# A change to a kernel

A Trainium2 kernel in Tile. Each change is traced through the code before it is run; then its result is given, and at the end why.

## The inputs

From the reference program:

~~~python
D_MODEL = 1024
BATCH = 1
SEQ = 512
DEPTH = 1
N_HEADS = 8
N_KV_HEADS = 2
HEAD_DIM = 64
GQA_GROUP = N_HEADS // N_KV_HEADS
ATTN_DIM = N_HEADS * HEAD_DIM
KV_DIM = N_KV_HEADS * HEAD_DIM
WINDOW = 128
ATTN_BLOCK = 128
ROT_DIM = HEAD_DIM // 4
ROPE_THETA = 500000.0
CONV_DIM = D_MODEL // 2
CONV_WIDTH = 3
SPLIT_SIZES = (ATTN_DIM, KV_DIM, KV_DIM, CONV_DIM, CONV_DIM, CONV_DIM, D_MODEL, D_MODEL)
PROJ_WIDTH = sum(SPLIT_SIZES)
SPLIT_POINTS = tuple(int(v) for v in np.cumsum(SPLIT_SIZES)[:-1])
N_GROUPS = 4
EXPERTS_PER_GROUP = 8
N_EXPERTS = N_GROUPS * EXPERTS_PER_GROUP
TOP_K = 2
D_FF_EXPERT = D_MODEL // 4
MOE_BLOCK = 128
NORM_EPS = 1e-6
MASK_VALUE = -1e30
DEPTH_2 = 2
ROPE_DIM = HEAD_DIM // 4
Q_BLOCK = 128
D_FF = 4 * D_MODEL
A_HEADS = 8
A_NOPE = HEAD_DIM - ROPE_DIM
A_KV_RANK = 256
IDX_HEADS = 8
IDX_DIM = 64
TOPK_MAX = 256
B_HEADS = 8
C_HEADS = 16
C_KV_GROUPS = 2
C_HPG = C_HEADS // C_KV_GROUPS
CMP_LEN = 32
CMP_STRIDE = 16
CMP_HIDDEN = 2 * HEAD_DIM
def setup_inputs(seed=0):
    out = dict(first_inputs(seed))
    for name, value in second_inputs(seed + 1).items():
        if name != "x":
            out[name + "_2"] = value
    return out
def setup_inputs(seed=0):
    import zlib
    import numpy as np
    out = dict(_drawn_inputs(seed))
    spreads = {}
    factors = {'q_norm_g': 6.533,
     'k_norm_g': 6.849,
     'attn_sink': 8.0,
     'b_router_group': 7.468,
     'b_router_expert': 4.617,
     'attn_norm_2': 3.842,
     'a_kv_norm_2': 8.0,
     'a_kidx_norm_2': 6.146,
     'c_b_gate_2': 18.426,
     'c_pe_k_2': 134.875,
     'c_pe_v_2': 188.552,
     'final_norm_2': 22.824,
     'mlp_norm_2': 4.717}
    for name, (base, spread) in spreads.items():
        noise = np.random.default_rng([zlib.crc32(name.encode()), seed]).standard_normal(out[name].shape)
        drawn = base * np.exp(spread * noise) if base else spread * noise
        out[name] = __import__('jax').numpy.asarray(drawn.astype(out[name].dtype))
    for name, factor in factors.items():
        out[name] = (out[name] * factor).astype(out[name].dtype)
    return out
~~~

## The kernel

This version passes the check below. Parts that the changes do not touch are left out, as marked.

~~~python
import math
from collections import deque
from contextlib import ExitStack, nullcontext
import numpy as np
import concourse.bass as bass
import concourse.tile as tile
from concourse import mybir
from concourse._compat import with_exitstack
from concourse.masks import make_identity
F32 = mybir.dt.float32
F32R = mybir.dt.float32r
BF = mybir.dt.bfloat16
I32 = mybir.dt.int32
AF = mybir.ActivationFunctionType
OP = mybir.AluOpType
AX = mybir.AxisListType
T = 512
NT = 4
D = 1024
EPS = 1e-6
NEG = -1e30
ROPE_THETA = 500000.0
CAP = 48
M = 64 + CAP
HM = 72
NE = 32
# ... lines 27 to 32 left out
def flat(ap):
    return ap.rearrange("p a b -> p (a b)")
def bc_rows(src, n, rep=128):
    return bass.AP(tensor=src.tensor, offset=src.offset, ap=[[0, rep], [1, n]])
class Weights:
# ... lines 38 to 45 left out
        self.look = 4
        self.cuts = 2
        self.engines = None
    def add(self, key, shape, parts, whole=False):
# ... lines 50 to 99 left out
    def ahead(self):
        cut, dma = self.cuts, self.look
        n, r, f = self.limit or len(self.units), self.reserve, self.k.freeq
        def ready():
            return sum(u[3] is not True for u in self.units[self.n_take:self.n_cut])
        while self.n_cut < n and ready() < cut and len(f) >= r + 2 + (self.n_cut == self.n_dma):
            self.split()
        r += 2 * max(0, cut - ready())
        while self.n_dma < min(self.n_take + dma, n) and len(f) >= r + 1:
            self.dma()
# ... lines 110 to 120 left out
class Kern:
    def __init__(self, ctx, tc, I, out, dbg):
# ... lines 123 to 125 left out
        self.cst = ep(tc.tile_pool(name="cst", bufs=1))
        self.big = ep(tc.tile_pool(name="big", bufs=1))
        self.wk = ep(tc.tile_pool(name="wk", bufs=2))
        self.psum = ep(tc.tile_pool(name="psum", bufs=1, space=bass.MemoryType.PSUM))
        self.dram = ep(tc.tile_pool(name="dram", bufs=1, space=bass.MemoryType.DRAM))
# ... lines 131 to 134 left out
        self.W = Weights(self)
# ... lines 136 to 148 left out
    def bank(self, shape=(128, 512), dtype=F32):
        i = self.freeb.popleft()
        t = self.psum.tile(list(shape), dtype, tag=f"b{i}", name="ps")
        self.tag[id(t)] = (i, t)
        return t
    def free(self, *bs):
        for b in bs:
            i, _ = self.tag.pop(id(b))
            self.freeb.append(i)
    def need(self, n):
        self.W.reserve = n
# ... lines 160 to 172 left out
    def mm3(self, ps, ah, al, bh, bl, first, last):
        mm = self.nc.tensor.matmul
        mm(ps, ah, bh, start=first, stop=False)
        mm(ps, ah, bl, start=False, stop=False)
        mm(ps, al, bh, start=False, stop=last)
# ... lines 178 to 181 left out
    def tm_gen(self, key, xT, nk, n, evac, nu=None):
        banks = [self.bank() for _ in range(NT)]
# ... lines 184 to 234 left out
    def fm(self, keys, xT, nf, evac, pump=0, mix=None):
        n = 0
        for full in self.fm_gen(keys, xT, nf, evac):
# ... lines 238 to 240 left out
            elif mix and n < 6 and full is not None:
                next(mix)
                n += 1
    def fm_gen(self, keys, xT, nf, evac):
# ... lines 245 to 247 left out
        banks = [self.bank() for f in range(n)]
        c = 0
        def part(f, c0, c1):
            hl, s, b = hls[f // nf], slice(f % nf * 128, f % nf * 128 + 128), banks[f]
# ... lines 252 to 255 left out
        if len(keys) > 1:
            c = T // 2
            for f in range(n):
                yield from part(f, 0, c)
        for f in range(n):
            yield from part(f, c, T)
            evac(f, banks[f])
            self.free(banks[f])
# ... lines 264 to 266 left out
    def transposes(self, srcs, rows, evac):
        b = self.bank()
        for i, s in enumerate(srcs):
            self.nc.tensor.transpose(b[0:rows, i * 128:(i + 1) * 128], s, self.idf)
# ... lines 271 to 278 left out
    def norm_scale(self, src):
        st = self.wk.tile([128, 4], F32, name="nst", bufs=4)
        junk = self.wk.tile([128, D], BF, name="junk", tag="a2", bufs=8)
        self.nc.scalar.activation(junk, src, AF.Square, accum_out=st[:, 0:1])
        self.rsqrt(st[:, 2:3], st[:, 0:1], D, st[:, 1:2], st[:, 3:4])
        return st[:, 2:3]
    def rsqrt(self, dst, ss, n, a, b):
        v = self.nc.vector
        v.tensor_scalar(a, ss, 1.0 / n, EPS, op0=OP.mult, op1=OP.add)
        v.tensor_scalar(dst.bitcast(I32), a.bitcast(I32), -0.5, 1597463007.0, op0=OP.mult, op1=OP.add)
        v.tensor_scalar(a, a, -0.5, None, op0=OP.mult)
        for _ in range(3):
# ... lines 291 to 296 left out
    def gain(self, src, queue=None):
        g = self.wk.tile([128, D], F32, name="gB", bufs=1)
        (queue or self.nc.gpsimd).dma_start(g, bc_rows(src, D))
        return g
    def norm_T(self, gB, pool=True):
# ... lines 302 to 304 left out
        def step(t):
            xn = self.wk.tile([128, D], F32, name="xn", tag="a4", bufs=3)
            self.norm_rows(self.xr(t), gB, xn, pool)
            self.split_T(t, xn, hs, ls)
        return [(hs[k // 4][:, k % 4, :], ls[k // 4][:, k % 4, :]) for k in range(8)], step
    def norm_halves(self, gB, use):
        nc, wk, D2 = self.nc, self.wk, D // 2
        held = {}
        def square(x, dst):
            junk = wk.tile([128, D], BF, name="junk", tag="a2", bufs=8)
            nc.scalar.activation(junk[:, 0:D2], x, AF.Square, accum_out=dst)
        def pre(t, h):
            s = slice(h * D2, (h + 1) * D2)
            xn = wk.tile([128, D], F32, name="xn", tag="a4", bufs=3)
            st = wk.tile([128, 4], F32, name="nst", bufs=4)
            held[t] = xn, st
            square(self.xr(t)[:, s], st[:, 0:1])
            nc.vector.tensor_scalar(st[:, 1:2], st[:, 0:1], -0.5 / D, -0.5 * EPS, op0=OP.mult, op1=OP.add)
            nc.vector.tensor_tensor(xn[:, s], self.xr(t)[:, s], gB[:, s], op=OP.mult)
        def post(t, h):
            s, o = slice(h * D2, (h + 1) * D2), slice((1 - h) * D2, (2 - h) * D2)
            xn, st = held.pop(t)
            v, x = nc.vector, self.xr(t)
            p, b, a, r = [st[:, i:i + 1] for i in range(4)]
            square(x[:, o], p)
            v.scalar_tensor_tensor(a, p, -0.5 / D, b, op0=OP.mult, op1=OP.add)
            v.tensor_scalar(r.bitcast(I32), a.bitcast(I32), -0.5, 519526879.0, op0=OP.mult, op1=OP.add)
# ... lines 332 to 335 left out
            nc.scalar.activation(xn[:, s], xn[:, s], AF.Copy, scale=r)
# ... lines 337 to 344 left out
    def split_T(self, t, src, hs, ls):
        nc = self.nc
        for half in range(len(hs)):
            b = self.bank()
            for i in range(4):
                k = half * 4 + i
                nc.tensor.transpose(b[:, i * 128:(i + 1) * 128], src[:, k * 128:(k + 1) * 128], self.idf)
            bv = b.rearrange("p (k t) -> p k t", k=4)
            s = slice(t * 128, (t + 1) * 128)
            nc.scalar.copy(hs[half][:, :, s], bv)
            nc.vector.tensor_tensor(ls[half][:, :, s], bv, hs[half][:, :, s].bitcast(F32), op=OP.subtract)
            self.free(b)
    def xr(self, t):
        return self.x[t // 2][:, t % 2]
    def get_x(self, src, queue=None):
        self.x = [self.q([128, 2, D], F32, "x") for _ in range(2)]
        for t in range(NT):
            (queue or self.nc.scalar).dma_start(self.xr(t), src[t * 128:(t + 1) * 128])
    def park_x(self):
        for t in range(NT):
            self.nc.scalar.dma_start(self.xd[t * 128:(t + 1) * 128], self.xr(t))
        self.put(*self.x)
    def park_row(self, t):
        self.nc.scalar.dma_start(self.xd[t * 128:(t + 1) * 128], self.xr(t))
# ... lines 369 to 375 stand in the diff
        for t in tiles:
            x = v[:, t]
            c = self.rt[:, t, None, 0:16].to_broadcast([128, nh, 16])
            s1 = self.rt[:, t, None, 16:24].to_broadcast([128, nh, 8])
            s2 = self.rt[:, t, None, 24:32].to_broadcast([128, nh, 8])
            a = self.wk.tile([128, nh, 16], F32, name="ropa", tag="a1", bufs=3)
            b = self.wk.tile([128, nh, 16], F32, name="ropb", tag="a1", bufs=3)
            nc.vector.tensor_mul(a[:, :, 0:8], x[:, :, 8:16], s1)
# ... lines 384 to 386 left out
    def head_norm(self, v, n, nh, gB, scale=None):
        nc = self.nc
        st = self.wk.tile([128, 4, NT * nh], F32, name="hst", bufs=1)
        for t in range(NT):
            sq = self.wk.tile([128, nh * n], F32, name="hsq", tag="a2", bufs=8)
            sv = sq.rearrange("p (h n) -> p h n", h=nh)
            nc.vector.tensor_mul(sv, v[:, t], v[:, t])
            nc.vector.tensor_reduce(st[:, 0, t * nh:(t + 1) * nh], sv, axis=AX.X, op=OP.add)
        self.rsqrt(st[:, 2], st[:, 0], n, st[:, 1], st[:, 3])
        if scale is not None:
            nc.vector.tensor_scalar(st[:, 2], st[:, 2], scale, None, op0=OP.mult)
        for t in range(NT):
            x = v[:, t]
            nc.vector.tensor_mul(x, x, st[:, 2, t * nh:(t + 1) * nh, None].to_broadcast([128, nh, n]))
            nc.vector.tensor_mul(x, x, gB[:, None, :].to_broadcast([128, nh, n]))
    def prep_q(self, v, heads, q1):
        nc = self.nc
        for i, h in enumerate(heads):
            src = self.wk.tile([128, NT, 128], F32, name="qsrc", tag="a2", bufs=8)
# ... lines 406 to 408 left out
            def evac(b):
                nc.scalar.copy(q1[:, i, :], b)
            self.transposes([src[:, t, :] for t in range(NT)], 128, evac)
    def prep_k(self, v, heads, k1, k2):
        nc = self.nc
        for i, h in enumerate(heads):
            src = self.wk.tile([128, NT, 2, 64], F32, name="qsrc", tag="a2", bufs=8)
            lo = self.wk.tile([128, NT, 2, 64], F32, name="ksrc", tag="a2", bufs=8)
            x = v[:, :, h, None, :].to_broadcast([128, NT, 2, 64])
            nc.vector.tensor_copy(src.bitcast(F32R), x)
            nc.vector.tensor_tensor(lo, x, src, op=OP.subtract)
            self.transposes([flat(src[:, t]) for t in range(NT)], 128,
                            lambda b: nc.scalar.copy(k1[:, i, :], b))
            self.transposes([flat(lo[:, t]) for t in range(NT)], 128,
                            lambda b: nc.vector.tensor_copy(k2[:, i, :], b))
    def attend(self, items, pump=1, tail=None):
        for k, _ in enumerate(self.attending(items)):
            if k % pump == 0:
                self.pump(1)
            if tail and k >= 3 * len(items):
                for _ in range(2):
                    next(tail, None)
    def attending(self, items, depth=4):
        nc, wk = self.nc, self.wk
# ... lines 433 to 441 left out
        def tiles(s, g):
            a, i = items[s]
            c = 0
            for t in a.sg[g]:
                k0, k1 = a.keys(t)
                n = (k1 - k0) * 128
                yield t, k0, k1, slice(c, c + n)
                c += n
        def scores(s, g):
            a, i = items[s]
            while a.q1 is None:
                self.pump(1)
            kv = a.kv(i)
            b = S[s, g] = self.bank()
            for t, k0, k1, c in tiles(s, g):
                ts, ks = slice(t * 128, (t + 1) * 128), slice(k0 * 128, k1 * 128)
                masks = a.masks(t)
                nc.tensor.matmul(b[:, c], a.q1[:, i, ts], a.k1[:, kv, ks], start=True, stop=False)
                q2 = a.q1 if a.q2 is None else a.q2
# ... lines 461 to 464 left out
        def peak(s, g):
# ... lines 466 to 468 left out
            for t, _, _, c in tiles(s, g):
                nm = sm[s][:, 0, t:t + 1]
                if a.sink is None:
                    nc.vector.tensor_reduce(nm, S[s, g][:, c], axis=AX.X, op=OP.max, negate=True)
                else:
                    nc.vector.tensor_reduce(nm, S[s, g][:, c], axis=AX.X, op=OP.max)
                    nc.vector.tensor_scalar(nm, nm, a.sink[:, i:i + 1], -1.0, op0=OP.max, op1=OP.mult)
        def exps(s, g):
            a, i = items[s]
            if g == 0:
                P[s] = wk.tile([128, 1280], F32, name="P", tag="a4", bufs=3)
            b, m = S.pop((s, g)), sm[s]
            for t, _, _, c in tiles(s, g):
                p = cols(a, t)
                nc.scalar.activation(P[s][:, p:p + c.stop - c.start], b[:, c], AF.Exp, bias=m[:, 0, t:t + 1],
                                     accum_out=m[:, 1, t:t + 1])
                if a.sink is not None:
                    nc.scalar.activation(m[:, 2, t:t + 1], a.sink[:, i:i + 1], AF.Exp, bias=m[:, 0, t:t + 1])
            self.free(b)
        def shares(s, g):
# ... lines 489 to 491 left out
            u = slice(min(u), max(u) + 1, max(1, max(u) - min(u)))
            if a.sink is not None:
                nc.vector.tensor_tensor(m[:, 1, u], m[:, 1, u], m[:, 2, u], op=OP.add)
            nc.vector.reciprocal(m[:, 3, u], m[:, 1, u])
            for t, _, _, c in tiles(s, g):
# ... lines 497 to 499 left out
                nc.gpsimd.tensor_scalar(x, x, r, 1.0 if a.gate is None else a.gate[:, t, i:i + 1],
                                        op0=OP.mult, op1=OP.mult)
        def turn(s, g):
            a, i = items[s]
            b, c = self.bank(), 0
# ... lines 505 to 509 left out
            for j in a.pg[g]:
                t0, t1 = a.queries(j)
                js.append((j, t0, t1, c))
                for t in range(t0, t1):
                    p = cols(a, t) + (j - a.keys(t)[0]) * 128
                    nc.tensor.transpose(b[:, c:c + 128], P[s][:, p:p + 128], self.idf)
# ... lines 516 to 623 left out
class Trunk(Kern):
    def plan(self):
        I, W = self.I, self.W
# ... lines 627 to 691 left out
        W = self.W
# ... lines 693 to 701 left out
    def consts(self):
        nc, I, c = self.nc, self.I, self.cst
        self.W.reserve = 13
        self.xd = self.dram.tile([T + CAP, D], F32, name="xd")
        self.hd = self.dram.tile([T, D], F32, name="hd")
# ... lines 707 to 710 left out
        self.idf = c.tile([128, 128], F32, name="idf")
# ... lines 712 to 722 left out
        self.before = tri("before", BF, 1.0, 0.0, 1, -1)
# ... lines 724 to 726 left out
        self.onesb = c.tile([128, 128], BF, name="onesb")
        nc.vector.memset(self.onesb, 1.0)
    def consts2(self):
# ... lines 730 to 743 left out
        self.br = c.tile([128, 36], F32, name="br")
        nc.gpsimd.dma_start(self.br[:, 0:4], bc_rows(I["b_router_group"], 4))
        nc.gpsimd.dma_start(self.br[:, 4:36], bc_rows(I["b_router_expert"], 32))
        self.wr = c.tile([128, 8, 36], F32, name="wr")
# ... lines 748 to 750 left out
        for i, (st, base) in enumerate(((1, 0), (T, -CAP))):
# ... lines 752 to 765 left out
        self.even = c.tile([128, 2], F32, name="even")
# ... lines 767 to 775 left out
    def mixer1(self):
# ... lines 777 to 783 left out
        kt_ = self.wk.tile([128, NT, 2, 64], F32, name="k", tag="a2", bufs=8)
        v, vv = self.q([128, NT, 2, 64], F32, "v"), self.q([128, NT, 1, 128], F32R, "vv")
        self.tm("q", xT, 4, 512, lambda t, b: nc.vector.tensor_copy(flat(qt[:, t]), b))
        def kv_evac(t, b):
            nc.vector.tensor_copy(kt_[:, t], b[:, 0:128].rearrange("p (h c) -> p h c", h=2))
            bv = b[:, 128:256].rearrange("p (h c) -> p h c", h=2)
            nc.scalar.copy(v[:, t], bv[:, 0:1].to_broadcast([128, 2, 64]))
            nc.scalar.copy(vv[:, t, :, 0:64], bv[:, 1:2])
# ... lines 792 to 796 left out
        def prep():
# ... lines 798 to 802 left out
            self.head_norm(qt, 64, 8, self.qg, scale=0.125)
# ... lines 804 to 808 left out
        self.bg.append(prep())
        ch, cl = self.q([128, 4, T], F32R, "cTh"), self.q([128, 4, T], F32R, "cTl")
        cu = self.q([128, 4, T], F32, "cu")
        self.W.reserve = 3
        cx, up = cu[:, 0:2], cu[:, 2:4]
        cw = self.wk.tile([4, T], F32, name="cwr", tag="a2", bufs=8)
# ... lines 815 to 817 left out
        b = self.bank()
        for f in range(4):
            nc.tensor.transpose(b[:, f * 4:f * 4 + 4], cw[:, f * 128:(f + 1) * 128], self.idf[0:4, 0:4])
        nc.vector.tensor_copy(flat(self.cw), b[:, 0:16])
        self.free(b)
        for u in range(2):
            self.fm(f"cx{u}", xT, 2, lambda f, b: nc.scalar.copy(cx[:, f], b), pump=1)
            self.fm(f"cc{u}", xT, 2, lambda f, b: nc.vector.tensor_mul(up[:, f], b, cx[:, f]), pump=1)
            def cb_evac(f, b):
                g = u * 2 + f
                cv = self.wk.tile([128, T], F32, name="cv", tag="a2", bufs=8)
                w = self.cw[:, g]
                nc.vector.tensor_scalar(cv, up[:, f], w[:, 1:2], w[:, 3:4], op0=OP.mult, op1=OP.add)
                for z, (d, x) in ((0, (slice(1, T), slice(0, T - 1))), (2, (slice(0, T - 1), slice(1, T)))):
# ... lines 832 to 834 left out
                nc.scalar.copy(ch[:, g], cv)
# ... lines 836 to 839 left out
        self.W.reserve = 7
# ... lines 841 to 852 left out
        self.bg.append(prep2())
# ... lines 854 to 856 left out
        def ga():
            sg[0].append(self.q([128, 4, T], F32, "sg"))
# ... lines 859 to 862 left out
        self.W.reserve = 5
        self.dump("attn", oh.bitcast(F32))
        next(ga0, None)
        for z in (0, 1, 1):
            sg[z].append(self.q([128, 4, T], F32, "sg"))
        g8 = self.wk.tile([8, 128], F32, name="g8", tag="a1", bufs=3)
        nc.gpsimd.dma_start(g8, self.I["norm2_g"].rearrange("o (k p) -> (o k) p", p=128))
        b = self.bank()
        nc.tensor.transpose(b[:, 0:8], g8, self.idf[0:8, 0:8])
        nc.vector.tensor_tensor(self.wr, self.wr, b[:, 0:8, None].to_broadcast([128, 8, 36]), op=OP.mult)
# ... lines 873 to 881 left out
        self.W.reserve = 6
# ... lines 883 to 886 left out
        for u in range(2):
            def ap_evac(f, b):
                nc.vector.tensor_mul(sg[0][u][:, f], b, sg[0][u][:, f])
            def cp_evac(f, b):
# ... lines 891 to 893 left out
                nc.scalar.copy(mh[u][:, f], s)
# ... lines 895 to 901 left out
        self.W.look, self.W.cuts = 16, 2
        banks = [[self.bank() for _ in range(2)] for _ in range(NT)]
        def part(hl, u, n, t):
            s = slice(t * 128, (t + 1) * 128)
            for k in range(4):
                self.mm3(banks[t][n], mh[u][:, k, s], ml[u][:, k, s], hl[0][:, k], hl[1][:, k], u + k == 0, u * k == 3)
        for n in range(2):
            hl = self.W.take(f"wo{n}/0")
            for t in range(NT):
                part(hl, 0, n, t)
            self.W.done(hl)
        self.put(mh[0], ml[0])
        self.route_begin()
        us = [self.W.take(f"wo{n}/1") for n in range(2)]
        self.W.cuts, self.W.look = 0, 11
        self.W.ahead()
# ... lines 918 to 959 stand in the diff
        self.pos = c.tile([128, NT, 2], F32, name="pos")
        self.key = c.tile([128, NT, 2], F32, name="key")
        self.gate = c.tile([128, NT, 2], F32, name="gate")
        self.gidx = c.tile([2 * CAP, NE // 2], I32, name="gidx")
        self.sidx = c.tile([2 * CAP, NE], I32, name="sidx")
# ... lines 965 to 1002 stand in the diff
        ps = slice(2 * p, 2 * p + 2)
        s = wk.tile([128, 10, 2], F32, name="rs", bufs=2)
        oh = wk.tile([128, 2, 4], F32, name="rw", bufs=2)
        top = wk.tile([128, 2, 8], F32, name="rt8", bufs=2)
        ix = wk.tile([128, 2, 8], mybir.dt.uint32, name="rix", bufs=2)
        ef = wk.tile([128, 2, 2], F32, name="ref", bufs=2)
        pr = wk.tile([128, 2, 2, NE], F32, name="rv", tag="a1", bufs=3)
        ER = wk.tile([128, 3, 2, 2 * NE], F32, name="rE", tag="a2", bufs=8)
        E, RI, RG = [ER[:, i].rearrange("p t (k e) -> p t k e", k=2) for i in range(3)]
        self.RI[p], self.RG[p] = RI, RG
        def bc(x, n):
            return x[:, :, None].to_broadcast([128, 2, n])
        G = L[:, :, 0:4]
        red(s[:, 0], G, axis=AX.X, op=OP.max)
        tt(oh, G, bc(s[:, 0], 4), op=OP.is_equal)
        stt(oh, oh, -1000.0, self.io8[:, None, 0:4].to_broadcast([128, 2, 4]), op0=OP.mult, op1=OP.add)
        red(s[:, 1], oh, axis=AX.X, op=OP.min)
        tt(oh, oh, bc(s[:, 1], 4), op=OP.not_equal)
        lm = pr[:, 0]
        stt(lm.rearrange("p t (g e) -> p t g e", g=4), oh[:, :, :, None].to_broadcast([128, 2, 4, 8]), NEG,
            L[:, :, 4:36].rearrange("p t (g e) -> p t g e", g=4), op0=OP.mult, op1=OP.add)
        for t in range(2):
            nc.vector.max(top[:, t], lm[:, t])
        for t in range(2):
            nc.vector.max_index(ix[:, t], top[:, t], lm[:, t])
        nc.vector.tensor_copy(ef, ix[:, :, 0:2])
# ... lines 1029 to 1036 stand in the diff
            nc.tensor.matmul(o, self.before, self.C[:, t], start=True, stop=t == 0)
            for y in range(t):
                nc.tensor.matmul(o, self.onesb, self.C[:, y], start=False, stop=y == t - 1)
        tt(RI, E, self.tok[:, ps, None, None].to_broadcast([128, 2, 2, NE]), op=OP.mult)
        pos = self.pos[:, ps]
        bv = b[:, 0:2 * NE].rearrange("p (t e) -> p t e", t=2)
        tt(pr, E, bv[:, :, None, :].to_broadcast([128, 2, 2, NE]), op=OP.mult)
        self.free(b)
        red(pos, pr, axis=AX.X, op=OP.add)
        P1 = self.P1[p] = wk.tile([128, 4, 2 * CAP], F32, name="P1", tag="a2", bufs=8)
        tt(P1, pos.rearrange("p t k -> p (t k)")[:, :, None].to_broadcast([128, 4, 2 * CAP]),
           flat(self.io64)[:, None, :].to_broadcast([128, 4, 2 * CAP]), op=OP.is_equal)
        def rest():
            tt(oh, G, bc(s[:, 0], 4), op=OP.subtract)
            tt(s[:, 2:4].rearrange("p k t -> p t k"), top[:, :, 0:2], top[:, :, 0:1].to_broadcast([128, 2, 2]),
# ... lines 1052 to 1054 left out
            red(s[:, 4], oh, axis=AX.X, op=OP.add)
            tt(s[:, 5], s[:, 2], s[:, 3], op=OP.add)
            tt(s[:, 5], s[:, 4], s[:, 5], op=OP.mult)
            nc.vector.reciprocal(s[:, 6], s[:, 5])
            for k in range(2):
                tt(self.gate[:, ps, k], s[:, 2 + k], s[:, 6], op=OP.mult)
            tt(RG, E, self.gate[:, ps, :, None].to_broadcast([128, 2, 2, NE]), op=OP.mult)
            tt(pr, E, self.io32[:, 1, None, None, :].to_broadcast([128, 2, 2, NE]), op=OP.mult)
            red(self.key[:, ps], pr, axis=AX.X, op=OP.add)
            tt(self.key[:, ps], self.key[:, ps], pos, op=OP.add)
# ... lines 1065 to 1084 stand in the diff
            for i in range(4):
                self.tabled = self.nc.tensor.matmul(b[0:2 * CAP, 0:NE], self.P1[p][:, i], R[p][:, i // 2, i % 2],
# ... lines 1087 to 1093 stand in the diff
    def moe(self):
        nc, c, wk = self.nc, self.cst, self.wk
        self.put(*self.x)
        XT = {}
        self.W.reserve = 5
        self.W.limit = [u[0] for u in self.W.units].index("bv/0")
        self.W.look, self.W.cuts = 16, 0
        self.W.ahead()
# ... lines 1102 to 1110 stand in the diff
                in_offset=bass.IndirectOffsetOnAxis(ap=self.gidx[:, p:p + 1], axis=0))
        def xt(p):
            xg = rows[:, p % 2]
            for half in range(2):
# ... lines 1115 to 1122 stand in the diff
                    bv = b[:, 0:8 * CAP].rearrange("p (k e c) -> p k e c", k=4, e=2)[:, :, e]
# ... lines 1124 to 1130 stand in the diff
        def mm2(b, x, h, lo, first, last):
            nc.tensor.matmul(b[0:M], x, h, start=first, stop=False)
            return nc.tensor.matmul(b[0:M], x, lo, start=False, stop=last)
        def both(dst, b):
            nc.scalar.copy(dst, b[64:M])
            nc.vector.tensor_tensor(dst, b[0:CAP], dst, op=OP.add)
        def up(e):
            self.W.look = max(3, int(17 - 1.2 * e))
            self.W.cuts = 2 if e < 8 else 1
            b = self.bank()
            for i in range(2):
                hl = self.W.take(f"gu{e}/{i}")
                x = XT.pop((e, i))
                for k in range(4):
                    ins = mm2(b.rearrange("p (w f) -> p w f", w=2), x[:, k], hl[0][:, :, k], hl[1][:, :, k], i + k == 0,
                              i + k == 4)
                if i == 0:
                    self.W.done(hl)
                    if e > 0:
                        hidT(e - 1)
            gu = wk.tile([CAP, 512], F32, name="gu", tag="a2", bufs=8)
            hid = hid0
            sl = wk.tile([CAP, 256], F32, name="sl", tag="a1", bufs=3)
            both(gu, b)
            self.free(b)
            nc.scalar.activation(sl, gu[:, 0:256], AF.Silu)
            nc.vector.scalar_tensor_tensor(hid[0:CAP], gu[:, 256:512], self.gsl[0:CAP, e:e + 1], sl, op0=OP.mult,
                                           op1=OP.mult)
            H[e] = hid
            self.W.done(hl)
            return ins
        def hidT(e):
            b = self.bank()
            hid = H[e]
            for i in range(2):
                nc.tensor.transpose(b[:, i * 128:(i + 1) * 128], hid[:, i * 128:(i + 1) * 128], self.idf)
            bv = b[:, 0:256].rearrange("p (k c) -> p k c", k=2)
            H[e] = hq = wk.tile([128, 2, HM], F32, name="hT", tag="a1", bufs=3)
            nc.scalar.copy(hq, bv[:, :, 0:HM])
            self.free(b)
        def down(e):
            hq = H.pop(e)
            w = self.W.take(f"dn{e}")
            y = wk.tile([CAP, D], F32, name="y", tag="a4", bufs=3)
            for n in range(2):
                b = self.bank()
                s = slice(n * 512, (n + 1) * 512)
                for k in range(2):
                    nc.tensor.matmul(b[0:HM], hq[:, k], w[0][:, k, s], start=k == 0, stop=k == 1)
                if n:
                    nc.scalar.copy(y[:, s], b[0:CAP])
                else:
                    nc.vector.tensor_copy(y[:, s], b[0:CAP])
                self.free(b)
            if e >= NE - 3:
                self.need(5)
            self.W.done(w)
            nc.gpsimd.indirect_dma_start(
# ... lines 1189 to 1194 stand in the diff
            self.W.ahead()
        b = self.bank()
        for t in range(NT):
# ... lines 1198 to 1215 stand in the diff
        hidT(NE - 1)
        down(NE - 1)
        self.put(rows)
        self.overflow()
        self.W.look, self.W.cuts = 4, 2
        xT, step = self.norm_T(self.gain(self.I["attn_norm_2"][0]), False)
        self.get_x(self.xd, nc.sync)
        for t in range(NT):
            step(t)
        self.put(*self.x)
        self.W.limit = [u[0] for u in self.W.units].index("bq0")
        return xT
    def overflow(self):
        nc, wk, tc, I = self.nc, self.wk, self.tc, self.I
        with tc.If(self.most > CAP):
            h2 = [self.q([128, 2, D], F32, "oh2") for _ in range(2)]
            for t in range(NT):
                nc.sync.dma_start(h2[t // 2][:, t % 2], self.hd[t * 128:(t + 1) * 128])
            gu = [self.q([128, 4, T], F32, "ogu") for _ in range(2)]
            dn = self.q([128, 2, D], F32, "odn")
            oh = self.q([128, NT, 3, 128], F32, "ooh")
            xg = self.q([128, 8 + NT, 128], F32, "oxg")
            xgT, gT = xg[:, 0:8], xg[:, 8:8 + NT]
            yq = self.q([128, 2, D], F32, "oy")
            y, hid, sl, hT = yq[:, 0], yq[:, 1, 0:256], yq[:, 1, 256:512], yq[:, 1, 512:768]
# ... lines 1241 to 1244 left out
            nc.vector.tensor_scalar(key[:, 1], self.pos, float(CAP), -1e6, op0=OP.is_lt, op1=OP.mult)
            nc.vector.tensor_tensor(key[:, 0], self.key, key[:, 1], op=OP.add)
            key = key[:, 0]
            with tc.For_i(0, NE, 1) as e:
                for i in range(2):
                    ks = slice(4 * i, 4 * i + 4)
# ... lines 1251 to 1254 left out
                for blk in range(4):
# ... lines 1256 to 1264 left out
                    for half in range(2):
                        b = self.bank()
                        for i in range(4):
                            c = (half * 4 + i) * 128
                            for t in range(NT):
                                nc.tensor.matmul(b[:, i * 128:(i + 1) * 128], h2[t // 2][:, t % 2, c:c + 128],
                                                 oh[:, t, 2], start=t == 0, stop=t == NT - 1)
                        nc.vector.tensor_copy(flat(xgT[:, half * 4:half * 4 + 4]), b)
                        self.free(b)
                    b = self.bank()
# ... lines 1275 to 1279 left out
                    b = self.bank()
                    for i in range(2):
                        nc.tensor.transpose(b[:, i * 128:(i + 1) * 128], hid[:, i * 128:(i + 1) * 128], self.idf)
                    nc.vector.tensor_copy(hT, b[:, 0:256])
                    self.free(b)
                    for n in range(2):
                        s = slice(n * 512, (n + 1) * 512)
                        b = self.bank()
                        for k in range(2):
                            nc.tensor.matmul(b, hT[:, k * 128:(k + 1) * 128], dn[:, k, s], start=k == 0, stop=k == 1)
                        nc.vector.tensor_copy(y[:, s], b)
                        self.free(b)
                    self.transposes([oh[:, t, 0] for t in range(NT)], 128,
                                    lambda b: nc.vector.tensor_copy(flat(gT), b))
                    for t in range(NT):
                        z = wk.tile([128, D], F32, name="oz", tag="a4", bufs=3)
                        for n in range(2):
                            s = slice(n * 512, (n + 1) * 512)
                            b = self.bank()
# ... lines 1299 to 1302 left out
            self.put(*gu, dn, oh, xg, yq, *h2)
    def mlp(self, l, xT):
        nc, wk = self.nc, self.wk
        sub, add = OP.subtract, OP.add
        H = T // 2
        for c in range(4):
            B2, S31, S24 = [[self.q([128, 4, T], F32R, f"hT{i}") for i in "hl"] for _ in range(3)]
            A11 = [wk.tile([128, 4, H], F32R, name="a11", tag="a4", bufs=3) for _ in "hl"]
            z = {}
            def split(dst, k, x):
                nc.scalar.copy(dst[0][:, k], x)
                nc.vector.tensor_tensor(dst[1][:, k], x, dst[0][:, k].bitcast(F32), op=sub)
            def evac(g, b):
                k = g // 2
                r = wk.tile([128, T], F32, name="relu", tag="a2", bufs=8)
                s = z[g % 2] = wk.tile([128, T], F32, name="cv", tag="a2", bufs=8)
# ... lines 1319 to 1321 left out
                if g % 2 == 0:
                    split(A11, k, s[:, 0:H])
                    z["y"] = y = wk.tile([128, T], F32, name="cv", tag="a2", bufs=8)
# ... lines 1325 to 1330 left out
                w = wk.tile([128, T], F32, name="cv", tag="a2", bufs=8)
# ... lines 1332 to 1344 left out
            lo, hi = slice(0, H), slice(H, T)
# ... lines 1346 to 1349 left out
            banks = {}
            order = self.late if c == 3 else self.order
            def product(o, i, hl):
                at, th, n = home[o]
                new = (at, i) not in banks
                if new:
                    banks[at, i] = self.bank()
                b, (a, cols) = banks[at, i], left[o]
                s = slice(cols.start + i * 128, cols.start + (i + 1) * 128)
                for k in range(4):
                    mm = nc.tensor.matmul
# ... lines 1361 to 1406 left out
        nc, wk = self.nc, self.wk
        self.need(12)
        self.W.engines = (nc.vector, nc.vector)
# ... lines 1410 to 1467 left out
        self.W.limit = None
# ... lines 1469 to 1539 left out
        self.W.look = 3
# ... lines 1541 to 1560 left out
        self.W.look = 2
# ... lines 1562 to 1605 left out
        self.W.look = 4
        self.put(*qk, av, avv, sc_q)
        self.W.engines = None
# ... lines 1609 to 1611 left out
        for _ in abo:
# ... lines 1613 to 1618 left out
        nc, wk = self.nc, self.wk
# ... lines 1620 to 1627 left out
        nc, wk = self.nc, self.wk
        pt, w1t, _ = w
# ... lines 1630 to 1666 left out
    def mixer3(self, xT):
        nc, wk, I = self.nc, self.wk, self.I
# ... lines 1669 to 1750 left out
        def cmp(z):
# ... lines 1752 to 1766 left out
            st = wk.tile([128, 3, NT * 4], F32, name="cst", bufs=2)
# ... lines 1768 to 1833 left out
        self.W.cuts = 1
# ... lines 1835 to 1878 left out
        for k, _ in enumerate(steps):
# ... lines 1880 to 1887 left out
        for _ in co:
# ... lines 1889 to 1940 left out
~~~

## The check

Each version is built for the chip and then run in the instruction-level simulator with its race detector on. The run must end, and the outputs must be finite and agree with the reference within bounds. A version can fail by a data race, a semaphore race, a deadlock, NaN or inf, wrong values, a read of memory that it has not written, or a refusal by the build. The simulator fills memory that was never written with NaN and refuses most reads of bytes that still belong to an earlier tile. Tile gives a tile its slot at its first write; tiles of one tag take their slots in the order in which the code first writes them, while other ready work may be reordered; a deadlock over slots is found when the kernel is built.

## Change 1, to the kernel above

~~~diff
--- before.py
+++ after.py
@@ -369,7 +369,7 @@
     def add_x(self, n):
         def evac(t, b):
             xs = self.xr(t)[:, n * 512:(n + 1) * 512]
-            self.nc.vector.tensor_tensor(xs, b, xs, op=OP.add)
+            return self.nc.vector.tensor_tensor(xs, b, xs, op=OP.add)
         return evac
     def rope(self, v, nh, tiles=range(NT)):
         nc = self.nc
@@ -918,42 +918,46 @@
         for t in range(NT):
             for n in range(2):
                 part(us[n], 1, n, t)
-                self.add_x(n)(t, banks[t][n])
+                with self.after(self.hold if t == NT - 1 and n else None):
+                    self.added = self.add_x(n)(t, banks[t][n])
                 self.free(banks[t][n])
-                if t == NT - 1 and n == 0:
-                    self.route_step(t - 1)
+                if t == NT - 1:
+                    if n == 0:
+                        self.route_step(t - 1)
                     with self.tc.high_priority(400):
-                        self.route_half(t)
+                        self.route_half(t, n)
             if 0 < t < NT - 1:
                 self.route_step(t - 1)
         self.put(mh[1], ml[1])
         for hl in us:
             self.W.done(hl)
-        self.route_step(NT - 1)
+        with self.tc.high_priority(400):
+            self.route(1, self.L)
+            self.tables()
         self.dump("x1", self.x)
-    def logits(self, x, b):
-        nc, wk = self.nc, self.wk
-        for half in range(2):
-            hT = wk.tile([128, 4, 128], F32, name="hT", tag="a2", bufs=8)
-            bt = self.bank()
-            for i in range(4):
-                k = half * 4 + i
-                nc.tensor.transpose(bt[:, i * 128:(i + 1) * 128], x[:, k * 128:(k + 1) * 128], self.idf)
-            (nc.scalar.copy if half else nc.vector.tensor_copy)(flat(hT), bt)
-            self.free(bt)
-            for i in range(4):
-                k = half * 4 + i
-                mm = nc.tensor.matmul(b, hT[:, i], self.wr[:, k], start=k == 0, stop=k == 7)
-            yield mm
+    def logits(self, x, b, half, ins=None):
+        nc = self.nc
+        hT = self.wk.tile([128, 4, 128], F32, name="hT", tag="a2", bufs=8)
+        bt = self.bank()
+        for i in range(4):
+            k = half * 4 + i
+            nc.tensor.transpose(bt[:, i * 128:(i + 1) * 128], x[:, k * 128:(k + 1) * 128], self.idf)
+        with self.after(ins):
+            nc.scalar.copy(flat(hT), bt)
+        self.free(bt)
+        for i in range(4):
+            k = half * 4 + i
+            mm = nc.tensor.matmul(b, hT[:, i], self.wr[:, k], start=k == 0, stop=k == 7)
+        return mm
+    def after(self, ins):
+        return nullcontext() if ins is None else self.tc.issue_after(ins.ins)
     def warm(self, n, ins):
-        nc = self.nc
         b = self.bank()
-        with self.tc.issue_after(ins.ins):
+        with self.after(ins):
             for _ in range(n):
-                ins = nc.tensor.matmul(b, self.onesb, self.onesb[:, None, :].to_broadcast([128, 4, 128]),
-                                       start=True, stop=True)
+                self.nc.tensor.matmul(b, self.onesb, self.onesb[:, None, :].to_broadcast([128, 4, 128]),
+                                      start=True, stop=True)
         self.free(b)
-        return ins
     def route_begin(self):
         c = self.cst
         self.C = c.tile([128, NT, NE], BF, name="C")
@@ -965,38 +969,63 @@
         self.gsl = c.tile([2 * CAP, NE], F32, name="gsl")
         self.gB2 = self.gain(self.I["norm2_g"])
         self.P1, self.RI, self.rests, self.RG = {}, {}, [], {}
-        self.half = []
     def route_step(self, t):
         with self.tc.high_priority(400):
             self.route_tile(t)
-    def route_half(self, t):
-        i = t % 2
-        if i == 0:
-            self.lb = self.bank()
-            self.L = self.wk.tile([128, 2, 36], F32, name="rL", bufs=2)
-        self.half.append(self.logits(self.xr(t), self.lb[:, i * 36:(i + 1) * 36]))
-        next(self.half[0])
+    def routed_rows(self, t):
+        h = self.wk.tile([128, D], F32, name="h2", tag="a4", bufs=3)
+        return h, [y.rearrange(f, k=8) for y, f in ((h, "p (k q) -> p q k"), (self.xr(t), "p (q k) -> p q k"),
+                                                    (self.gB2, "p (q k) -> p q k"))]
+    def route_rows(self, t, h, r):
+        self.nc.scalar.activation(h, h, AF.Copy, scale=r)
+        self.nc.scalar.dma_start(self.hd[t * 128:(t + 1) * 128], h)
+        self.park_row(t)
     def route_tile(self, t):
         nc, wk = self.nc, self.wk
         i = t % 2
-        if not self.half:
-            self.route_half(t)
-        x, o = self.xr(t), self.lb[:, i * 36:(i + 1) * 36]
-        self.logged = next(self.half.pop())
+        if i == 0:
+            self.L = wk.tile([128, 2, 36], F32, name="rL", bufs=2)
+        x, b = self.xr(t), self.bank()
+        o = b[:, 0:36]
+        h, (hk, xk, gk) = self.routed_rows(t)
+        self.hold = nc.vector.tensor_tensor(hk, xk, gk, op=OP.mult)
+        for half in range(2):
+            self.logits(x, o, half)
         r = self.norm_scale(x)
-        nc.vector.scalar_tensor_tensor(self.L[:, i], o, r, self.br, op0=OP.mult, op1=OP.add)
-        h = wk.tile([128, D], F32, name="h2", tag="a4", bufs=3)
-        hk, xk, gk = h.rearrange("p (k q) -> p q k", k=8), x.rearrange("p (q k) -> p q k", k=8), self.gB2.rearrange(
-            "p (q k) -> p q k", k=8)
-        nc.vector.tensor_tensor(hk, xk, gk, op=OP.mult)
-        nc.scalar.activation(h, h, AF.Copy, scale=r)
-        nc.scalar.dma_start(self.hd[t * 128:(t + 1) * 128], h)
-        self.park_row(t)
+        rL = nc.vector.scalar_tensor_tensor(self.L[:, i], o, r, self.br, op0=OP.mult, op1=OP.add)
+        if t == NT - 2:
+            self.rL = rL
+        self.free(b)
+        self.route_rows(t, h, r)
         if i == 1:
-            self.free(self.lb)
             self.route(t // 2, self.L)
-        if t == NT - 1:
-            self.tables()
+    def route_half(self, t, n):
+        nc, wk, v, D2 = self.nc, self.wk, self.nc.vector, D // 2
+        if n == 0:
+            self.part = self.bank(), self.routed_rows(t), wk.tile([128, 4], F32, name="nst", bufs=4)
+        b, (h, (hk, xk, gk)), st = self.part
+        x, o, q, s = self.xr(t), b[:, 0:36], slice(n * 64, n * 64 + 64), slice(n * D2, (n + 1) * D2)
+        with self.after(self.added):
+            m = v.tensor_tensor(hk[:, q], xk[:, q], gk[:, q], op=OP.mult)
+        if n == 0:
+            with self.after(self.rL), self.after(self.hold):
+                self.hold = v.tensor_scalar(st[:, 3:4], st[:, 3:4], 0.0, None, op0=OP.mult) if 0 else m
+        junk = wk.tile([128, D], BF, name="junk", tag="a2", bufs=8)
+        sq = nc.scalar.activation(junk[:, 0:D2], x[:, s], AF.Square, accum_out=st[:, n:n + 1])
+        self.logged = self.logits(x, o, n, sq if n else None)
+        if n == 0:
+            return
+        p0, p, a, r = [st[:, i:i + 1] for i in range(4)]
+        with self.after(m):
+            v.tensor_scalar(a, p0, EPS * D, p, op0=OP.add, op1=OP.add)
+            v.tensor_scalar(a, a, -0.5 / D, None, op0=OP.mult)
+            v.tensor_scalar(r.bitcast(I32), a.bitcast(I32), -0.5, 519526879.0, op0=OP.mult, op1=OP.add)
+            for _ in range(3):
+                v.scalar_tensor_tensor(p, r, a, r, op0=OP.mult, op1=OP.mult)
+                v.scalar_tensor_tensor(r, p, 1.5, r, op0=OP.add, op1=OP.mult)
+            v.scalar_tensor_tensor(self.L[:, t % 2], o, r, self.br, op0=OP.mult, op1=OP.add)
+        self.free(b)
+        self.route_rows(t, h, r)
     def route(self, p, L):
         nc, wk = self.nc, self.wk
         tt, red, stt = nc.vector.tensor_tensor, nc.vector.tensor_reduce, nc.vector.scalar_tensor_tensor
@@ -1029,8 +1058,6 @@
         tt(E, ef[:, :, :, None].to_broadcast([128, 2, 2, NE]),
            self.io32[:, 0, None, None, :].to_broadcast([128, 2, 2, NE]), op=OP.is_equal)
         tt(self.C[:, ps], E[:, :, 0], E[:, :, 1], op=OP.add)
-        if p:
-            self.warm(8, self.logged)
         b = self.bank()
         for i in range(2):
             t, o = 2 * p + i, b[:, i * NE:(i + 1) * NE]
@@ -1065,20 +1092,21 @@
         self.rests.append(rest)
     def tables(self):
         nc = self.nc
-        with self.tc.issue_after(self.logged.ins):
-            b = self.table(self.RI)
-        self.warm(20, self.tabled)
+        b = self.table(self.RI)
+        self.warm(24, self.tabled)
         x = self.wk.tile([2 * CAP, 2, NE], F32, name="tmp", tag="a1", bufs=3)
         u, v = x[:, 0], x[:, 1]
         stt = nc.vector.scalar_tensor_tensor
         nc.vector.tensor_scalar(u, b[0:2 * CAP, 0:NE], 0.0, self.spare[0:2 * CAP, 0:1], op0=OP.is_equal, op1=OP.mult)
         stt(v, u, -1.0, b[0:2 * CAP, 0:NE], op0=OP.add, op1=OP.add)
         nc.vector.tensor_scalar(u[:, 0:NE:2], v[:, 0:NE:2], self.even[0:2 * CAP, 0:1], None, op0=OP.mult)
-        stt(self.gidx, v[:, 1:NE:2], self.even[0:2 * CAP, 1:2], u[:, 0:NE:2], op0=OP.mult, op1=OP.add)
-        self.routed = nc.vector.tensor_copy(self.sidx, v)
+        self.placed = stt(self.gidx, v[:, 1:NE:2], self.even[0:2 * CAP, 1:2], u[:, 0:NE:2], op0=OP.mult, op1=OP.add)
+        with self.after(self.placed):
+            self.routed = nc.vector.tensor_copy(self.sidx, v)
         self.free(b)
         for f in self.rests:
-            f()
+            with self.after(self.routed):
+                f()
     def table(self, R):
         b = self.bank()
         for p in range(2):
@@ -1087,7 +1115,7 @@
                                                     start=p == 0 and i == 0, stop=p == 1 and i == 3)
         return b
     def gates(self, ins):
-        with self.tc.issue_after(ins.ins):
+        with self.after(ins):
             b = self.table(self.RG)
         self.nc.scalar.copy(self.gsl, b[0:2 * CAP, 0:NE])
         self.free(b)
@@ -1102,9 +1130,6 @@
         rows = self.q([2 * CAP, 2, D], F32, "xg")
         self.W.reserve = 0
         self.W.look, self.W.cuts = 16, 2
-        with self.tc.issue_after(self.routed.ins):
-            self.W.ahead()
-        self.W.look, self.W.cuts = 17, 2
         def load(p):
             nc.gpsimd.indirect_dma_start(
                 out=rows[:, p % 2], out_offset=None, in_=self.hd[:, :], bounds_check=T - 1, oob_is_err=False,
@@ -1115,8 +1140,8 @@
                 b = self.bank()
                 for i in range(4):
                     k = half * 4 + i
-                    ins = nc.tensor.transpose(b[:, i * 2 * CAP:(i + 1) * 2 * CAP], xg[:, k * 128:(k + 1) * 128],
-                                              self.idf[0:2 * CAP, 0:2 * CAP])
+                    nc.tensor.transpose(b[:, i * 2 * CAP:(i + 1) * 2 * CAP], xg[:, k * 128:(k + 1) * 128],
+                                        self.idf[0:2 * CAP, 0:2 * CAP])
                 for e in range(2):
                     x = XT[2 * p + e, half] = wk.tile([128, 4, M], F32R, name="xgT", tag="a2", bufs=8)
                     nc.gpsimd.memset(x[:, :, CAP:64].bitcast(F32), 0.0)
@@ -1124,7 +1149,6 @@
                     nc.scalar.copy(x[:, :, 0:CAP], bv)
                     nc.vector.tensor_tensor(x[:, :, 64:M], bv, x[:, :, 0:CAP].bitcast(F32), op=OP.subtract)
                 self.free(b)
-            return ins
         H = {}
         hid0 = c.tile([128, 256], F32, name="hid")
         nc.gpsimd.memset(hid0, 0.0)
@@ -1189,6 +1213,13 @@
                 out=self.xd[:, :], in_=y, in_offset=None, compute_op=OP.add,
                 out_offset=bass.IndirectOffsetOnAxis(ap=self.sidx[0:CAP, e:e + 1], axis=0))
         load(0)
+        flag = wk.tile([128, 1], F32, name="flag", bufs=1)
+        nc.gpsimd.memset(flag, 0.0)
+        with self.after(self.routed):
+            lit = nc.vector.tensor_scalar(flag, flag, 1.0, None, op0=OP.add)
+        with self.after(lit):
+            self.W.ahead()
+        self.W.look, self.W.cuts = 17, 2
         load(1)
         mark = nc.sync.dma_start(self.scr, self.gidx[0:1, 0:1])
         with self.tc.issue_after(mark.ins), self.tc.issue_after(self.routed.ins):
@@ -1198,18 +1229,21 @@
             nc.tensor.matmul(b[0:1, 0:NE], self.onesb[:, 0:1], self.C[:, t], start=t == 0, stop=t == NT - 1)
         mf = wk.tile([1, 1], F32, name="ovf", bufs=1)
         mi = wk.tile([1, 1], I32, name="ovi", bufs=1)
-        nc.vector.tensor_reduce(mf, b[0:1, 0:NE], axis=AX.X, op=OP.max)
-        nc.vector.tensor_copy(mi, mf)
+        with self.after(self.routed):
+            nc.vector.tensor_reduce(mf, b[0:1, 0:NE], axis=AX.X, op=OP.max)
+            nc.vector.tensor_copy(mi, mf)
         self.free(b)
         self.most = nc.values_load(mi[0:1, 0:1], min_val=0, max_val=T)
-        self.gates(xt(0))
+        xt(0)
         load(2)
         for e in range(NE):
             ins = up(e)
             if e > 0:
                 down(e - 1)
+            else:
+                self.gates(ins)
             if e % 2 == 0 and e + 2 < NE:
-                with nullcontext() if e else self.tc.issue_after(ins.ins):
+                with self.after(None if e else ins):
                     xt(e // 2 + 1)
                 if e // 2 + 3 < NE // 2:
                     load(e // 2 + 3)
~~~

### Trace

1. Hunks in order.
 - `add_x`: `evac` now returns its instruction.
 - Output projection tail: for t = 3, n = 1 the add is issued after `self.hold`; `route_half(t, n)` runs for both n; `route(1, self.L)` and `tables()` close the block.
 - `logits`: a plain function per half, with one `hT` (tag `a2`) and one bank `bt`. `after` is new and `warm` uses it.
 - `route_half` split: `self.half` goes; `routed_rows` (tag `a4`), `route_rows`, a new `route_tile` and a new `route_half` (`nst`, `a2`, one held bank) come in.
 - `route`: eight warm matmuls removed.
 - `tables`: warm count 24, edges from `self.placed` and `self.routed`.
 - `gates`: uses `after`.
 - `moe`: `W.ahead()` moves behind `load(0)` and a new `flag` tile; `xt` no longer returns; the overflow maximum is issued after `routed`; `self.gates(...)` moves from before the expert loop to after `up(0)`.

2. Banks in the projection tail. `banks` takes 4 x 2 = 8. At t = 0 two are freed, and no routing step runs. At t = 1, four are free when `route_step(0)` takes `b` and `bt`. At t = 3, n = 0, seven are free; `route_tile(2)` takes and returns its banks, and `route_half(3, 0)` keeps `b` and returns `bt`. At n = 1, `banks[3][1]` is still its own bank. No empty `popleft` arises.

3. Are the logits of row tile 3 accumulated correctly across two calls? `start=k == 0` falls in n = 0 and `stop=k == 7` in n = 1, both into `o = b[:, 0:36]`. The transposes go to `bt`, another bank, so no second start clears the held bits. The Trainium skill places the clearing on the whole bank and quadrants of the starting matmul, and only one group uses this bank. Closed.

4. Does the half multiply cover the right columns? `xk` maps column q*8+k, so q in 0..63 is columns 0..511, exactly the half that `add_x(0)` has finished. The other half runs at n = 1 after `add_x(1)`. `h` is fully written before `nc.scalar.activation(h, h, AF.Copy, scale=r)`. Closed.

5. Is there an edge cycle around `self.hold`? The `if 0 else m` expression traces nothing in its `with`, so `self.hold = m`. `m` needs `add_x(0)(3, ...)` and `self.added`, the same instruction. `add_x(1)(3, ...)` is then issued after `m`. The direction is always forward in code order. Closed.

6. The norm arithmetic: `a = -0.5/D * (p0 + EPS*D + p)`, which is -0.5(mean + eps). The magic constant and the form (p + 1.5) r with p = r a r give a Newton step for the inverse root. `st[:, 0]` and `st[:, 1]` are both written by `accum_out=st[:, n:n + 1]` before the read; `p` is overwritten only after `a` has used it. Closed.

7. `self.L` for p = 1: `route_tile(2)` creates it and writes `[:, 0]`; `route_half(3, 1)` writes `self.L[:, t % 2]`, column 1. `route(1, self.L)` follows. `self.rL` is set at t = NT - 2 = 2, before its use. Closed.

8. `flag`: written by `nc.gpsimd.memset(flag, 0.0)` and then added to on VectorE, both SBUF. `W.ahead()` under `after(lit)` only adds issue edges on VectorE to later work. `lit` waits for `routed`, which does not depend on the weights cut there. Closed on the printed lines.

9. Slots of `a2` with `gates` moved later. Live at `xt(0)`: `P1[0]`, `P1[1]` and two `ER` tiles, plus four `xgT`, which is 8 of 8. The next writer is `gu` in `up(0)`. Its `both(gu, b)` needs the matmuls that read `XT(0,0)` and `XT(0,1)`, and those two tiles are popped and released by the same matmuls. So `gu` finds a slot without `gates`. After `gates` the four routing tiles go, and `xt(1)` fits. No slot deadlock here.

10. Who writes what `up(0)` reads? The instruction there is `nc.vector.scalar_tensor_tensor(hid[0:CAP], gu[:, 256:512], self.gsl[0:CAP, e:e + 1], sl, ...)`, with e = 0 reading `gsl[0:48, 0:1]`. The writer is `self.nc.scalar.copy(self.gsl, b[0:2 * CAP, 0:NE])` inside `gates`. Before the change, `self.gates(xt(0))` stood ahead of `for e in range(NE)`. After it, trip e = 0 is `ins = up(e)`, and then `else: self.gates(ins)`. The read is therefore traced before the write.

11. Is there some other write of `gsl`? It is created by `c.tile([2 * CAP, NE], F32, name="gsl")` in `route_begin`, under that name, in a pool of constants. `route_begin` goes on to `gB2` and the dictionaries with no memset. `rest` prints writes to `self.gate`, `RG` and `self.key`; three lines of it are left out, amid the softmax work on `s` and `oh`. `moe`, with `up`, `hidT` and `down`, is printed whole between the diff and the listing and contains no write of `gsl`. Only `gates` writes it.

12. Could the scheduler place the copy ahead of the read? Dependencies are drawn from the access history in traced order. At the read there is no earlier writer, so no read-after-write wait exists; the later `scalar.copy` becomes a write after a read and is made to wait for `up(0)`'s read. In addition, the `table(self.RG)` matmuls are issued after `ins`, the last matmul of `up(0)`. So the reorder cannot rescue it, and every schedule has the read first.

13. What does the read meet? `gsl` has had no write, so its slot is not even assigned by a write, and its bytes are unwritten or another tile's. If the bytes were let through, they would be NaN, which would enter `hid0`, then `hT`, then `y`, then the accumulate into `self.xd`. Later experts e >= 1 read a written `gsl` and are sound.

14. Remaining places. The overflow reduce reads `b[0:1, 0:NE]` from the matmuls over `self.C`, written in both `route` calls. `self.sidx` and `self.gidx` are written in `tables()` before `load(0)`. `warm(24, ...)` writes a private bank that is freed and never read. None of these fails.

15. Weighing. The single fault found is the moved `gates` call: a certain read of `gsl` column 0 by `up(0)` before its only writer. It is met on every schedule and as a read of unwritten memory before any output can show NaN. The forecast is a failure by reading memory never written, with NaN as the next most likely appearance and a build refusal of the unallocated tile as a lesser one.

Verdict before the run: it reads memory that it has not written, or goes out of bounds (chance of passing: 4 in 100).

### Result

The version read memory that it had not written, or went out of bounds.

~~~text
RuntimeError: Attempt to read data for sbuf tensor gsl_2668 (id: 230) accessed memory that's uninitialized
~~~

## Trying a fix

Steps 10 to 13 found it: the `gsl` in the message is the tile that `up(0)` reads as `self.gsl[0:CAP, e:e + 1]`. The repair must trace `gates` before that read; to keep it still behind the matmuls of `up(0)`, it belongs inside `up`.

~~~diff
--- before.py
+++ after.py
@@ -1178,4 +1178,6 @@
             both(gu, b)
             self.free(b)
+            if e == 0:
+                self.gates(ins)
             nc.scalar.activation(sl, gu[:, 0:256], AF.Silu)
             nc.vector.scalar_tensor_tensor(hid[0:CAP], gu[:, 256:512], self.gsl[0:CAP, e:e + 1], sl, op0=OP.mult,
@@ -1241,6 +1243,4 @@
             if e > 0:
                 down(e - 1)
-            else:
-                self.gates(ins)
             if e % 2 == 0 and e + 2 < NE:
                 with self.after(None if e else ins):
~~~

The copy into `gsl` is now traced before the multiply that reads it, so that read waits for it. `gates` takes one bank just after `up` has freed its own, and `gu` finds an `a2` slot from the `xgT` tiles as before. All edges run forward, so no cycle arises. The remaining risk is a later fault in the expert loop or overflow part that the early stop hid. Chance of passing: 85 in 100.

The patched version passed the check.

The run confirms that tracing `gates` inside `up(0)` before the multiply closes the read; the patched version was not run on a chip. What is given up is the call's place behind the whole of `up(0)`, so expert 0's multiply waits for the gate table. The other hunks ran together and are not proven singly.

## Why change 1 failed

Dependencies come from accesses in traced order, so a read traced before its writer has nothing to wait for, and the later write is ordered behind it. Before the change, `self.gates(xt(0))` ahead of `for e in range(NE)` protected the read. A chip would be harmed by the code's own order (not run): expert 0 would be scaled by whatever those SBUF bytes held, and the result accumulated into `self.xd`.

The trace in hindsight. Steps 10 to 12 decided it and hold: the read at e = 0, the single printed writer, and the traced order that no schedule can turn round. Step 11 leaned in part on three left-out lines of `rest`; the message settles that nothing there had written the bytes read. Step 13 left open whether the bytes were unwritten or another tile's; the message says uninitialized. The NaN path it described was not run, because the simulator stopped at the read. The slot count of step 9, 8 of 8 in `a2`, agrees with the patched version, which was built and ran to the end.

To carry over. When a change moves a call later in the code, list the tiles it writes and check that nothing traced between the old place and the new one reads a value which that call was to write; with a loop, the first trip counts too. The returned instruction may be the right point to wait on while the function returning it already contains the consumer.
